# A change to a kernel

A Trainium2 kernel in raw Bass. Each change is traced through the code before it is run; then its result is given, and at the end why.

## The inputs

From the reference program:

~~~python
D_MODEL = 1024
BATCH = 1
SEQ = 256
DEPTH = 1
MEM_LEN = 256
MEM_HEADS = 4
MEM_HEAD_DIM = D_MODEL // MEM_HEADS
A_HEADS = 8
A_HEAD_DIM = 64
A_WIDTH = A_HEADS * A_HEAD_DIM
MOBA_BLOCK = 256
MOBA_TOPK = 3
B_HEADS = 4
B_QK_DIM = 64
B_V_DIM = 2 * B_QK_DIM
B_QK_WIDTH = B_HEADS * 2 * B_QK_DIM
B_WIDTH = B_HEADS * B_V_DIM
MIX_WIDTH = A_WIDTH + B_WIDTH
IN_WIDTH = 3 * A_WIDTH + 2 * B_QK_WIDTH + B_WIDTH
IN_SPLITS = [A_WIDTH, 2 * A_WIDTH, 3 * A_WIDTH, 3 * A_WIDTH + B_QK_WIDTH, 3 * A_WIDTH + 2 * B_QK_WIDTH]
N_ATT_HEADS = A_HEADS + B_HEADS
REL_BUCKETS = 32
REL_MAX_DIST = 128
D_FF = -(-8 * D_MODEL // (3 * 256)) * 256
Q_BLOCK = 128
EPS = 1e-6
NEG_INF = -1e30
DEPTH_2 = 2
N_A = DEPTH_2 // 2
N_B = DEPTH_2 - N_A
N_MEM = 256
HEAD_DIM = 64
RWKV_HEADS = 12
RWKV_DIM = RWKV_HEADS * HEAD_DIM
MEM_DIM = MEM_HEADS * HEAD_DIM
MIX_WIDTH_2 = RWKV_DIM + MEM_DIM
DECAY_LORA = 64
AAA_LORA = 64
MV_LORA = 32
GATE_LORA = 128
A_IN = RWKV_IN + MEM_DIM
MLA_HEADS = 12
def setup_inputs(seed=0):
    out = dict(first_inputs(seed))
    for name, value in second_inputs(seed + 1).items():
        if name != "x":
            out[name + "_2"] = value
    return out
def setup_inputs(seed=0):
    import zlib
    import numpy as np
    out = dict(_drawn_inputs(seed))
    spreads = {}
    factors = {'moba_out_g': 3.377,
     'diff_subln_g': 3.821,
     'cross_norm_g': 8.0,
     'mem_norm_g': 8.0,
     'ffn_norm_g': 3.448,
     'mem_norm_g_2': 8.0,
     'a_norm1_g_2': 2.951,
     'a_aaa_bias_2': 3.092,
     'a_lnx_g_2': 6.161,
     'a_lnx_b_2': 4.619,
     'a_norm2_g_2': 3.496,
     'kv_norm_g_2': 8.0,
     'kv_latent_g_2': 8.0,
     'b_norm1_g_2': 8.0,
     'b_q_norm_g_2': 8.0,
     'b_norm2_g_2': 4.796,
     'final_norm_g_2': 2.857}
    for name, (base, spread) in spreads.items():
        noise = np.random.default_rng([zlib.crc32(name.encode()), seed]).standard_normal(out[name].shape)
        drawn = base * np.exp(spread * noise) if base else spread * noise
        out[name] = __import__('jax').numpy.asarray(drawn.astype(out[name].dtype))
    for name, factor in factors.items():
        out[name] = (out[name] * factor).astype(out[name].dtype)
    return out
~~~

## The kernel

This version passes the check below. Parts that the changes do not touch are left out, as marked.

~~~python
import math
import numpy as np
import concourse.bass as bass
from concourse import mybir
F32 = mybir.dt.float32
F32R = mybir.dt.float32r
I32 = mybir.dt.int32
ACT = mybir.ActivationFunctionType
ALU = mybir.AluOpType
AX = mybir.AxisListType
P = 128
S = 256
NT = S // P
D = 1024
KT = D // P
# ... lines 16 to 19 left out
HUGE = 3e38
EPS = 1e-6
LNX_EPS = 64e-5
RING = 4
UNIT = 2048
AHEAD = 3
A_HEADS, B_HEADS, MEM_HEADS, RW_HEADS, MLA_HEADS = 8, 4, 4, 12, 12
# ... lines 27 to 36 left out
class Signal:
    def __init__(self, nc, name, step=1, **stages):
        self.sem, self.step = nc.alloc_semaphore(name), step
        self.first, self.count, at = {}, stages, 0
        for stage, n in stages.items():
            self.first[stage] = at
            at += n
    def at(self, stage, n):
        assert 0 <= n < self.count[stage], (stage, n)
        return self.sem, self.step * (self.first[stage] + n + 1)
    def all(self, stage):
        return self.at(stage, self.count[stage] - 1)
# ... lines 49 to 51 left out
    def at(self, chain, n):
        return self.chains[chain].at("all", n)
    def all(self, chain):
        return self.chains[chain].all("all")
    def of(self, chain):
        return self.chains[chain].sem
class Steps:
    def __init__(self, nc, engine, name):
        self.engine, self.sem, self.n = engine, nc.alloc_semaphore(name), 0
    def mark(self, instruction):
        instruction.then_inc(self.sem, 1)
        self.n += 1
        return self.n
    def so_far(self):
        return self.sem, self.n
# ... lines 67 to 128 left out
GAINS = {n: (i, name, w) for i, (n, name, w) in enumerate((
    ("lambda", "diff_lambda", 256), ("moba", "moba_out_g", 512), ("sub", "diff_subln_g", P), ("lat", "kv_latent_g_2", 256),
    ("q", "b_q_norm_g_2", 512)))}
CHANNEL_GAINS = {n: (KT * i, name) for i, (n, name) in enumerate((
    ("mix", "mix_norm_g"), ("cross", "cross_norm_g"), ("ffn0", "ffn_norm_g"), ("final", "final_norm_g"), ("n1", "a_norm1_g_2"),
    ("ffn1", "a_norm2_g_2"), ("kv", "kv_norm_g_2"), ("b1", "b_norm1_g_2"), ("ffn2", "b_norm2_g_2"),
    ("last", "final_norm_g_2"), ("mem", "mem_norm_g"), ("mem2", "mem_norm_g_2")))}
ATTENTIONS = {"a": (8, 1, True), "b": (4, 2, True), "c": (4, 1, False), "m0": (4, 1, False), "m1": (4, 1, False),
              "l": (12, 1, True)}
def by_tile(channels):
    return channels.rearrange("p k (u t) -> p k u t", t=P)
def backwards(channels):
    return by_tile(channels)[:, :, :, ::-1]
LATENT_TURNS = [("k", 0, 2), ("k", 1, 7), ("k", 2, 2), ("k", 3, 4), ("k", 4, 2), ("k", 5, 5), ("q", 0, 4), ("q", 1, 2), ("q", 2, 5),
# ... lines 143 to 149 stand in the diff
    def __init__(self, nc, t, out_dram, total_units):
        self.nc, self.t, self.out_dram = nc, t, out_dram
        self.units, self.of = schedule()
        self.total_units = total_units
        self.signals()
        self.memory()
    def signals(self):
# ... lines 157 to 159 left out
        iters = {n: a[0] for n, a in att.items()}
        turns = {n: len(g) for n, g in TURNS.items()}
# ... lines 162 to 186 left out
        self.rstd_done = Signal(nc, "inverse_rms", **norms)
# ... lines 188 to 206 left out
        self.ch_hi = Signal(nc, "channels_hi", **turns)
        self.ch_lo = Signal(nc, "channels_lo", **turns)
# ... lines 209 to 219 left out
        self.mem_normed = Signal(nc, "memory_rows_normed", mem=2)
# ... lines 221 to 231 left out
        self.ht_a = Signal(nc, "heads_by_act", mk0=1, mk1=1, m1=1, l=6)
        self.qk = Signal(nc, "logits_made", **heads)
        self.maxed = Signal(nc, "logits_maxed", **heads)
        self.exped = Signal(nc, "exps", **heads)
        self.inverse = Signal(nc, "inverse_sums", **iters)
        self.e_turned = Signal(nc, "exps_turned", **iters)
# ... lines 238 to 244 stand in the diff
        self.rw_signals()
    def rw_signals(self):
        nc = self.nc
        self.bias_made = nc.alloc_semaphore("bias_lines_made")
        self.line_kept = nc.alloc_semaphore("bias_lines_kept")
        self.pe_once = Signal(nc, "pe_products", mixcols=1, cols=1, up=12, squares=1, gate=3, norms=3, rk=3)
        self.pool_once = Signal(nc, "pool_made", ident=1, half=1, ones=2, blocks=1, less=2, sig0=1, reset=1, causal=1, k_rot=2)
# ... lines 252 to 254 left out
        self.dve_once = Signal(nc, "dve_made", neg=1, mixcols=1, table=1, lam=3, masks=6, cols=3, scans=6, nrm=2,
# ... lines 256 to 289 left out
    def work(self, name, kb, shape, dtype=F32):
        size = 4 * int(np.prod(shape[1:]))
        assert kb * KB + size <= self.arena_size, (name, kb * KB + size, self.arena_size)
        return self.nc.alloc_sbuf_tensor_at(name, shape, dtype, offset=int(self.arena + kb * KB))
    def memory(self):
# ... lines 295 to 301 left out
        at = nc.sbuf_base + (-nc.sbuf_base) % 64
# ... lines 303 to 313 left out
        self.ident, self.minus_half = self.sb("ident", [P, P]), self.sb("minus_half", [P, 16])
        self.cols = self.sb("cols", [P, 64])
        self.row_rstd = self.sb("row_inverse_rms", [P, 8, 2])
        self.rstd2 = self.sb("rstd2", [P, 16])
        self.stats, self.lamb = self.sb("stats", [P, 4, 8]), self.sb("lambda_", [P, 8])
# ... lines 319 to 321 left out
        self.lnx_eps, self.unit = self.sb("lnx_eps", [P, 1]), self.sb("unit", [P, C])
# ... lines 323 to 329 left out
        work = self.work
        self.ptbuf = work("weights_t", 83, [P, 2 * 512])[:, :]
        self.lbuf = work("logits", 87, [P, 2, 384])
        self.ebuf = work("exps", 90, [P, 3 * 512])[:, :]
        self.diag_at = work("inverse_rms_diagonals", 92, [P, 4, P])
        self.bank = [nc.alloc_psum_tensor(f"bank{b}", [P, 512], F32)[:, :] for b in range(8)]
# ... lines 336 to 339 left out
        self.line, self.bias = work("bias_lines", 32, [NH, RL]), work("bias", 64, [P, NH, 384])
        self.proj = work("proj", 40, [P, NT, 2 * 512])
        self.mem1 = work("mem_rows", 16, [P, NT, D])
        self.wide_masks = work("wide_masks", 0, [P, 13, P])
        self.vector_rows = work("vector_rows", 7, [P, P])
        self.lprod = work("lambda_product", 7.5, [P, 2, 64])
        self.qT = [work("qT_a", 8, [P, 4, S]), work("qT_b", 48, [P, 4, S])]
        self.kT = [work("kT_a", 12, [P, 4, S]), work("kT_b", 52, [P, 4, S])]
        self.gain_rows = work("gain_rows", 6.5, [P, P])
# ... lines 349 to 355 stand in the diff
        self.mem1_squares = work("mem1_squares", 24, [P, NT, D])
        self.cross_v, self.mem_squares = work("cross_v", 16, [P, NT, D]), work("mem_squares", 0, [P, NT, D])
        self.mem2, self.mem2_squares = work("mem2_rows", 56, [P, NT, D]), work("mem2_squares", 44, [P, NT, D])
        self.cross_kT = work("cross_kT", 8, [P, KT, S])
        self.cqT = work("cross_qT", 48, [P, KT, S])
        self.mem_kT = [work(f"mem_kT_{n}", 4 * n, [P, 2, S]) for n in range(2)]
# ... lines 362 to 371 left out
        self.kk, self.lr = work("removal_key", 68, [P, RWB, S]), work("learning_rate", 74, [P, RWB, S])
# ... lines 373 to 383 left out
        self.kb = [work("key_rows_0", 54, [P, RW]), work("key_rows_1", 57, [P, RW]), in_channels("key_rows_2", 12.25, [P, RW])]
# ... lines 385 to 435 left out
    def rstd_cols(self, stage):
        if stage in ROW_NORMS:
            return self.row_rstd[:, ROW_NORMS.index(stage), :]
        return self.ch_rstd[:, CH_NORMS.index(stage), 0:2]
# ... lines 440 to 446 left out
    def attention(self, tag):
        n, step, bias = ATTENTIONS[tag]
        spans = (P, S) if bias else (S, S)
        dv = {"b": P, "c": 256}.get(tag, 64)
        return n, step, spans, (0, spans[0]), sum(spans), dv
    def in_turn(self, tag, i):
        n, step, _ = ATTENTIONS[tag]
# ... lines 454 to 456 left out
    def logit_operands(self, tag, h, tok, k):
        span = self.attention(tag)[2][tok]
        t0 = tok * P
        if tag == "c":
            return self.cqT[:, 2 * h + k, t0:t0 + P], self.cross_kT[:, 2 * h + k, 0:span]
        if tag == "l":
            return self.q96[:, h, t0:t0 + P], self.k96[:, h, 0:span]
        q, kt = {"m0": (self.qmT, self.mem_kT[0]), "m1": (self.qmT1, self.mem_kT[1]), "a": (self.qT[0], self.kT[0]),
                 "b": (self.qT[1], self.kT[1])}[tag]
        p0 = 64 * (h % 2)
        return q[p0:p0 + 64, h // 2, t0:t0 + P], kt[p0:p0 + 64, h // 2, 0:span]
# ... lines 468 to 478 left out
        at, w = {"a": (0, 64), "b": (512, P), "c": (0, 256), "l": (0, 64)}.get(tag, (RW, 64))
# ... lines 480 to 482 left out
    def exps(self, tag, j):
        n, step, _, _, total, _ = self.attention(tag)
        size, slot = 384 if total == 384 else 512, j % (4 if step == 2 or tag == "l" else 2)
        return self.ebuf[:, slot * size:slot * size + total]
# ... lines 487 to 499 left out
    def scale_of(self, tag):
        return {"c": 0.0625, "l": float(QK) ** -0.5}.get(tag, 0.125)
# ... lines 502 to 539 left out
def tensor_program(k):
    nc, PE, bank, ident = k.nc, k.nc.tensor, k.bank, k.ident[:, :]
    def matmul(out, lhs, rhs, start, stop):
        return nc.tensor.matmul(out, lhs, rhs, start=start, stop=stop)
# ... lines 544 to 546 left out
    def turns(stage, groups, *after):
        for sem, value in after:
            PE.wait_ge(sem, value)
        for n in groups:
            tok, k0, m = TURNS[stage][n]
            b = bank[k.turn_bank(stage, n)]
            for j in range(m):
                t = nc.tensor.transpose(b[:, j * P:(j + 1) * P], k.turn_source(stage, tok, k0 + j), ident)
            t.then_inc(k.turned.sem, 1)
# ... lines 556 to 558 left out
        if (stage, n, low) not in known:
# ... lines 560 to 562 left out
        if (stage, part, kk, low) not in known:
# ... lines 564 to 572 left out
        for tok in range(NT):
# ... lines 574 to 587 left out
        low, w = PASSES[p_]
# ... lines 589 to 615 left out
    def channel_block(out, u, cols, k0, n, pitch, x, start, stop, turned=None, split=None):
        s = u % RING
        for p_, (low, w) in enumerate(PASSES):
# ... lines 619 to 627 left out
    def channel_product(name, i, x, turned=None, split=None, between=None):
        u, k0, n = k.of[name][i]
        _, _, _, _, _, width, pitch = k.units[u]
        first, final, tiles = i == 0, i == len(k.of[name]) - 1, width // P
        PE.wait_ge(k.lo_done, u + 1)
        for m_ in range(tiles):
            m = channel_block(k.product_block(name, m_), u, m_ * P, k0, n, pitch, x, first and m_ % 2 == 0,
                              final and m_ % 2 == 1, turned, split)
            if final and m_ == 1 and tiles == 4:
                m.then_inc(k.blocks.sem, 1)
            if m_ == tiles - 1:
                m.then_inc(k.used, 1)
            if between is not None:
                between(m_)
    def channel_job(name, x, turned=None, split=None):
        for i in range(len(k.of[name])):
            channel_product(name, i, x, turned, split)
# ... lines 645 to 665 left out
    def heads_turned(stage, blocks, banks=(4, 5, 6, 7), freed=()):
        for n in range(0, len(blocks), 4):
# ... lines 668 to 670 left out
            for j, (src, rows) in enumerate(blocks[n:n + 4]):
                m = nc.tensor.transpose(b[0:rows, j * P:(j + 1) * P], src, ident)
            m.then_inc(k.ht_turned.sem, 1)
    def column_blocks(src, c0, n):
        return [(src[:, tok, c0 + b * P:c0 + (b + 1) * P], P) for b in range(n) for tok in range(NT)]
    def attention(tag, between=None, after=0):
# ... lines 677 to 691 stand in the diff
                        PE.wait_ge(*(k.maxed if bias else k.exped).at(tag, h - 2))
                for tok in range(NT):
                    for h in (h0, h0 + 1):
                        lhs, rhs = k.logit_operands(tag, h, tok, 0)
                        m = matmul(bank[4 + h % 2][:, off[tok]:off[tok] + spans[tok]], lhs, rhs, True, True)
                        if tok == NT - 1:
                            m.then_inc(k.qk.sem, 1)
            if 1 <= i <= n:
                e = k.exps(tag, (i - 1) * step)
                b = bank[6 + (i - 1) % 2]
                PE.wait_ge(*(k.inverse.at(tag, i - 1) if step == 2 else k.exped.at(tag, i - 1)))
                if i >= 3:
                    PE.wait_ge(*k.pt.at(tag, i - 3))
                for c in range(0, total, P):
                    m = nc.tensor.transpose(b[:, c:c + P], e[:, c:c + P], ident)
                m.then_inc(k.e_turned.sem, 1)
            if 2 <= i < n + 2:
                j_ = i - 2
                b, pt = bank[k.values_bank(tag, j_)], k.ptbuf[:, (j_ % 2) * 512:(j_ % 2) * 512 + total]
                PE.wait_ge(*k.pt.at(tag, j_))
# ... lines 712 to 719 left out
                m.then_inc(k.pv.sem, 1)
# ... lines 721 to 736 left out
    X, M, L, Q = (k.XH, k.XL), (k.MH, k.ML), (k.LH, k.LL), (k.QH, k.QL)
    PE.wait_ge(*k.pool_once.at("ident", 0))
    warm(18, 4)
    PE.wait_ge(k.io_mix, 16)
    nc.tensor.transpose(bank[3][:, 0:KT], k.gain_rows[0:KT, :], k.ident[0:KT, 0:KT]).then_inc(k.pe_once.sem, 1)
# ... lines 742 to 751 left out
    PE.wait_ge(*k.x_gained.all("mix"))
    PE.wait_ge(*k.x_kept.all("mix"))
# ... lines 754 to 756 left out
    unit = one_unit(beside, {n: X if n[0] == "i" else M for n in beside}, "in0", {"ck0": "mem"})
    unit()
    kept("in1")
    def beside_a(i):
        if i == 4:
# ... lines 762 to 766 left out
            nc.tensor.transpose(bank[3][:, P:P + n], k.gain_rows[0:n, :], k.ident[0:n, 0:n]).then_inc(k.pe_once.sem, 1)
        if i < 7:
            unit()
        if i == 4:
            PE.wait_ge(*k.dve_once.at("cols", 1))
# ... lines 772 to 776 left out
    PE.wait_ge(*k.pt.all("a"))
    PE.wait_ge(*k.o.all("a"))
    PE.wait_ge(*k.x_gained.all("mem"))
    def beside_b(i):
        unit()
        if i in (0, 3):
            unit()
    attention("b", beside_b)
    PE.wait_ge(*k.maxed.all("b"))
    PE.wait_ge(*k.pt.all("b"))
    kept("cv1")
    turns("mixed", (0, 1), k.normed.all("moba"))
    turns("mixed", (2, 3), k.normed.all("sub"))
    channel_job("out0", k.OC["mixed"], "mixed")
    turns("mem2", (0, 1, 2, 3), (k.io_mem[1], 16))
    PE.wait_ge(*k.o.all("b"))
    channel_job("out1", k.OC["mixed"])
    PE.wait_ge(*k.x_gained.all("mem2"))
    PE.wait_ge(*k.added.at("cross", 1))
    channel_product("cq0", 0, X, split=("cross", 0))
    channel_product("cq0", 1, X, split=("cross", 0))
    PE.wait_ge(*k.added.at("cross", 3))
    channel_product("cq1", 0, X)
    mean_squares("cross")
    channel_product("cq1", 1, X)
    unit = one_unit(["kv_m0", "kv_m1"], {"kv_m0": M, "kv_m1": M}, "cq0", {"kv_m0": "mem2"})
# ... lines 803 to 820 stand in the diff
    def feed_forward(n):
        name, stage = f"ff{n}", f"ffn{n}"
        def gates_and_values(pair, i):
            u, k0, nk = k.of[name][2 * pair + i]
            par = pair % 2
            PE.wait_ge(k.lo_done, u + 1)
            for j in range(2):
                for c in range(2):
                    m = channel_block(bank[2 * par + j][:, c * S:(c + 1) * S], u, 256 * j + P * c, k0, nk, 512, X,
# ... lines 830 to 922 left out
        for sem, value in freed:
            PE.wait_ge(sem, value)
        rows = k.kcat if which == "k" else k.qr
        for j, (h, tok) in enumerate((h, tok) for h in (2 * pair, 2 * pair + 1) for tok in range(NT)):
# ... lines 927 to 953 left out
    def way_out(kk, blocks, first=False, final=False):
        i, at = divmod(kk, 4)
# ... lines 956 to 980 left out
        _, _, spans, off, total, _ = k.attention("l")
# ... lines 982 to 1032 left out
        for tok in range(NT):
# ... lines 1034 to 1047 left out
    nc, PE, bank, ident = k.nc, k.nc.tensor, k.bank, k.ident[:, :]
# ... lines 1049 to 1160 left out
        elif piece in ("values", "rhs"):
# ... lines 1162 to 1255 left out
def vector_program(k):
    nc, V, bank = k.nc, k.nc.vector, k.bank
# ... lines 1258 to 1265 left out
    def low_part(u, n):
        s, cols = u % RING, slice(n * UNIT // 4, (n + 1) * UNIT // 4)
        assert split["n"] == u
        V.wait_ge(k.hi_done, u + 1)
        low = V.tensor_tensor(k.w_lo[:, s, cols], k.w_raw[:, s, cols], k.w_hi[:, s, cols].bitcast(F32), ALU.subtract)
# ... lines 1271 to 1275 left out
        for tok in range(NT):
# ... lines 1277 to 1280 left out
    def channels_lo(stage, turns):
        hi, low = k.turn_target(stage)
        for n in turns:
            tok, k0, m = TURNS[stage][n]
            cols = (slice(None), slice(k0, k0 + m), slice(tok * P, (tok + 1) * P))
            V.wait_ge(*k.ch_hi.at(stage, n))
            V.tensor_tensor(low[cols], k.turned_blocks(stage, n), hi[cols].bitcast(F32), ALU.subtract).then_inc(k.ch_lo.sem, 1)
    def gained(stage, n, rows):
        tok, k0, m = TURNS[stage][n]
# ... lines 1290 to 1293 left out
    def gained_lo(stage, n, rows):
        hi, low = k.turn_target(stage)
        tok, k0, m = TURNS[stage][n]
        cols = (slice(None), slice(k0, k0 + m), slice(tok * P, (tok + 1) * P))
# ... lines 1298 to 1338 left out
        hi, low = k.split_target(stage, part)
        V.wait_ge(*k.x_hi.at(stage, KT * part + b))
        V.scalar_tensor_tensor(out=low[:, b, :], in0=k.x[:, b, :], scalar=k.split_gain(stage, part, b), in1=hi[:, b, :].bitcast(F32),
                               op0=ALU.mult, op1=ALU.subtract).then_inc(k.x_lo.sem, 1)
# ... lines 1343 to 1380 left out
    def attention(tag, between=None, finish=None):
        n, step, spans, off, total, dv = k.attention(tag)
        bias = ATTENTIONS[tag][2]
        def stat(j):
            return k.stats[:, j % 4, :]
        def inverse(i):
            h = i * step
            for j in range(h, h + step):
                V.wait_ge(*k.exped.at(tag, j))
# ... lines 1390 to 1392 left out
            if step == 1:
                r.then_inc(k.inverse.sem, 1)
                return
            V.wait_ge(*k.dve_once.all("lam"))
            V.wait_ge(*k.dve.so_far())
            k.dve.mark(V.tensor_scalar(stat(h + 1)[:, 6:8], stat(h + 1)[:, 4:6], k.lamb[:, 5:6], None, ALU.mult))
            E, E1 = k.exps(tag, h), k.exps(tag, h + 1)
            for tok in range(NT):
                a, z = off[tok], off[tok] + spans[tok]
                V.wait_ge(*k.dve.so_far())
                k.dve.mark(V.tensor_scalar(E1[:, a:z], E1[:, a:z], stat(h + 1)[:, 6 + tok:7 + tok], None, ALU.mult))
                V.wait_ge(*k.dve.so_far())
# ... lines 1405 to 1408 left out
            r.then_inc(k.inverse.sem, 1)
        def maxima(heads):
            for h in heads:
                V.wait_ge(*k.qk.at(tag, h))
                b, scale = bank[4 + h % 2], k.scale_of(tag)
                if h >= 4 and step == 1:
                    V.wait_ge(*k.o.at(tag, h - 4))
                if bias:
                    if h >= 2:
                        V.wait_ge(*k.exped.at(tag, h - 2))
# ... lines 1419 to 1422 left out
                    for tok in range(NT):
                        cols = slice(off[tok], off[tok] + spans[tok])
                        r = V.tensor_tensor_reduce(out=k.lbuf[:, h % 2, cols], in0=b[:, cols], in1=k.head_bias(tag, h)[:, cols],
                                                   scale=-scale, scalar=HUGE, op0=ALU.add, op1=ALU.min,
                                                   accum_out=stat(h)[:, tok:tok + 1])
                        if tok == 0:
                            k.dve.mark(r)
                    r.then_inc(k.maxed.sem, 1)
                    continue
                for tok in range(NT):
                    r = V.tensor_reduce(out=stat(h)[:, tok:tok + 1], in_=b[:, off[tok]:off[tok] + spans[tok]], axis=AX.X,
# ... lines 1434 to 1445 stand in the diff
                inverse(i)
            if 1 <= i <= n and step == 1:
                inverse(i - 1)
            if 2 <= i < n + 2 and step == 1:
                j = i - 2
                V.wait_ge(*k.pv.at(tag, j))
                V.wait_ge(*k.inverse.at(tag, j))
                V.tensor_tensor(k.head_out(tag, j), bank[k.values_bank(tag, j)][:, 0:NT * dv].rearrange("p (t d) -> p t d", t=NT),
                                stat(j)[:, 4:6].unsqueeze(2).to_broadcast((P, NT, dv)), ALU.mult).then_inc(k.o.sem, 1)
# ... lines 1455 to 1479 left out
    V.tensor_tensor(k.w_lo[:, 0, 0:1024], k.w_raw[:, 0, 0:1024], k.w_hi[:, 0, 0:1024].bitcast(F32), ALU.subtract).then_inc(k.first_lo, 1)
    V.wait_ge(k.hi_done, 1)
    V.tensor_tensor(k.w_lo[:, 0, 1024:UNIT], k.w_raw[:, 0, 1024:UNIT], k.w_hi[:, 0, 1024:UNIT].bitcast(F32),
                    ALU.subtract).then_inc(k.lo_done, 1)
# ... lines 1484 to 1487 left out
    V.tensor_tensor(k.tab_lo[:, :], k.tab[:, :], k.tab_hi[:, :].bitcast(F32), ALU.subtract).then_inc(k.dve_once.sem, 1)
# ... lines 1489 to 1499 left out
    V.tensor_reduce(out=k.lamb[:, 0:2], in_=k.lprod[:, :, :], axis=AX.X, op=ALU.add).then_inc(k.dve_once.sem, 1)
# ... lines 1501 to 1504 left out
    unit = one_unit(["in2", "in3", "in4", "in5", "ck0", "ck1", "cv0", "cv1"],
                    lambda name: (heads_kept if name in BY_CHANNELS else rows_of)(name))
    unit()
    def beside_a(i):
        if i == 4:
# ... lines 1510 to 1513 left out
            V.wait_ge(*k.pe_once.at("cols", 0))
            n = KT * len(CHANNEL_GAINS)
            V.tensor_copy(k.cols[:, 0:ROWS_LOADED], bank[3][:, 0:ROWS_LOADED]).then_inc(k.dve_once.sem, 1)
            V.tensor_copy(k.gcols[:, KT:n], bank[3][:, P + KT:P + n]).then_inc(k.dve_once.sem, 1)
            V.wait_ge(*k.dve_once.at("cols", 1))
# ... lines 1519 to 1537 left out
    def head_norm(i):
        V.wait_ge(*k.gain_loaded("sub"))
        for tok in range(NT):
            rows = k.xn[:, tok, 512 + P * i:640 + P * i]
            V.wait_ge(*k.rstd_done.at("sub", 2 * i + tok))
            V.scalar_tensor_tensor(out=rows, in0=rows, scalar=k.rstd2[:, 2 * i + tok:2 * i + tok + 1], in1=k.gain_of("sub"),
                                   op0=ALU.mult, op1=ALU.mult).then_inc(k.normed.sem, 1)
    attention("b", beside_b, head_norm)
    channels_lo("mixed", (0, 1, 2, 3))
    residual_job("out0", 0)
    gained_split("mem2", k.MG)
# ... lines 1549 to 1551 left out
    sum_blocks("cross")
    heads_kept("cq0")
    mean_squares("cross")
    product("cq1", 0)
    product("cq1", 1)
    heads_kept("cq1")
    def memory_values(name):
        n = int(name[-1])
        for tok in range(NT):
            V.wait_ge(*k.rows_a.at(name, tok))
# ... lines 1562 to 1569 stand in the diff
    def feed_forward(n):
        name, stage = f"ff{n}", f"ffn{n}"
        R = k.R[:, 0:1, :].to_broadcast((P, 2, S))
        def pairs(b):
            return bank[b][:, :].rearrange("p (k t) -> p k t", k=2)
        for pair in range(NPAIR):
# ... lines 1576 to 1594 left out
            V.tensor_tensor(k.HL[:, par, :, :], k.values[:, par, :, :], k.HH[:, par, :, :].bitcast(F32),
                            ALU.subtract).then_inc(k.hid_lo.sem, 1)
# ... lines 1597 to 1609 left out
        V.scalar_tensor_tensor(out=k.x[:, b, :], in0=k.x[:, b, :], scalar=k.gain_cols("final", b), in1=k.R[:, 0, :], op0=ALU.mult,
                               op1=ALU.mult).then_inc(k.x1.sem, 1)
# ... lines 1612 to 1614 left out
    V.wait_ge(*k.dve.so_far())
# ... lines 1616 to 1618 left out
    V.wait_ge(*k.dve.so_far())
    k.dve.mark(V.tensor_scalar(around, angle, 1.0 / (2 * math.pi), magic, ALU.mult, ALU.add))
    V.wait_ge(*k.dve.so_far())
    k.dve.mark(V.tensor_scalar(around, around, magic, None, ALU.subtract))
    src = angle
    for part in (6.28125, 0.0019350051879882812, 2 * math.pi - 6.28125 - 0.0019350051879882812):
        V.wait_ge(*k.dve.so_far())
        k.dve.mark(V.scalar_tensor_tensor(out=red, in0=around, scalar=-part, in1=src, op0=ALU.mult, op1=ALU.add))
# ... lines 1627 to 1654 left out
        for tok in range(NT):
# ... lines 1656 to 1690 left out
    def latent_attention():
        _, _, spans, off, total, _ = k.attention("l")
        high, low = k.OC["bmix"]
        def stat(j):
            return k.stats[:, j % 4, :]
        for i in range(MLA_HEADS + 4):
            if i < MLA_HEADS:
# ... lines 1698 to 1702 left out
                for tok in range(NT):
                    cols = slice(off[tok], off[tok] + spans[tok])
                    r = V.tensor_tensor_reduce(out=k.lbuf[:, i % 2, cols], in0=bank[4 + i % 2][:, cols], in1=k.causal[:, cols],
                                               scale=-k.scale_of("l"), scalar=HUGE, op0=ALU.add, op1=ALU.min,
                                               accum_out=stat(i)[:, tok:tok + 1])
# ... lines 1708 to 1712 left out
            if 1 <= i <= MLA_HEADS:
# ... lines 1714 to 1717 left out
                E = k.exps("l", j)
                for tok in range(NT):
                    cols = slice(off[tok], off[tok] + spans[tok])
# ... lines 1721 to 1747 left out
    nc, V, bank, sh = k.nc, k.nc.vector, k.bank, k.sh
    rB, kB = sh[:, 0:RWB, :], sh[:, RWB:2 * RWB, :]
    kk, lr, cs, ar = k.kk, k.lr, k.cs, k.ar
# ... lines 1751 to 1758 left out
        at = SHIFTED.index(b)
# ... lines 1760 to 1788 left out
        V.tensor_tensor_scan(out=cs[:, b, :, :].rearrange("p c t -> p (c t)"), data0=k.reset[:, :, :].rearrange("p c t -> p (c t)"),
                             data1=k.sig[:, b, :, :].rearrange("p c t -> p (c t)"), initial=0.0, op0=ALU.mult,
                             op1=ALU.add).then_inc(k.dve_once.sem, 1)
# ... lines 1792 to 1802 left out
        V.scalar_tensor_tensor(out=kk[:, b, :], in0=kB[:, b, :], scalar=k.col("a_k_k_2", b),
                               in1=bank[4 + b // 2][:, b % 2 * S:(b % 2 + 1) * S], op0=ALU.mult, op1=ALU.mult).then_inc(k.dve_once.sem, 1)
# ... lines 1805 to 1830 left out
        k.dve.mark(V.scalar_tensor_tensor(out=removals(half), in0=of_chunks(kk, half), scalar=-1.0, in1=decays(k.down, half, 0),
                                          op0=ALU.mult, op1=ALU.mult))
# ... lines 1833 to 1928 left out
        elif piece in ("rhs", "u") and n >= 2:
# ... lines 1930 to 1957 left out
    V, made = k.nc.vector, k.bank[5][made_side(n, 1), 0:RWB * C].rearrange("p (b v) -> p b v", b=RWB)
# ... lines 1959 to 1966 left out
def scalar_program(k):
    nc, A, bank = k.nc, k.nc.scalar, k.bank
# ... lines 1969 to 1978 left out
    def squares(stage, rows, width, junk=None):
        for tok in range(NT):
            A.activation((k.xn if junk is None else junk)[:, tok, 0:width], rows[:, tok, 0:width], ACT.Square,
                         scale=float(width) ** -0.5, accum_out=k.rstd_cols(stage)[:, tok:tok + 1]).then_inc(k.squares.sem, 1)
    def channels_hi(stage, turns):
        high, _ = k.turn_target(stage)
        for n in turns:
            tok, k0, m = TURNS[stage][n]
            A.wait_ge(*k.turned.at(stage, n))
            A.activation(high[:, k0:k0 + m, tok * P:(tok + 1) * P],
                         k.turned_blocks(stage, n), ACT.Copy).then_inc(k.ch_hi.sem, 1)
    def gained_hi(stage, gained, groups=(0, 1, 2, 3)):
        high, _ = k.turn_target(stage)
        for n in groups:
            tok, k0, m = TURNS[stage][n]
            cols = (slice(None), slice(k0, k0 + m), slice(tok * P, (tok + 1) * P))
# ... lines 1995 to 2000 left out
    def rows_of(name):
# ... lines 2002 to 2004 left out
        if norm is not None:
            A.wait_ge(*k.rstd_done.all(norm))
        for c in range(0, width, 512):
            w = min(512, width - c)
            A.activation(k.job_rows(name, 1)[:, c:c + w], bank[banks[per + c // 512]][:, 0:w], ACT.Copy,
                         scale=1.0 if norm is None else k.rstd_cols(norm)[:, 1:2]).then_inc(k.rows_a.sem, 1)
    def heads_kept(name):
        A.wait_ge(*k.blocks.at(name, 0))
        A.activation(k.job_heads(name, 0), k.product_bank(name, 0).rearrange("p (k t) -> p k t", k=2), ACT.Copy).then_inc(k.kept_a.sem, 1)
# ... lines 2014 to 2016 left out
        elif name not in BY_CHANNELS:
# ... lines 2018 to 2022 left out
    def split_hi(stage, part, b):
        high, _ = k.split_target(stage, part)
        A.activation(high[:, b, :], k.x[:, b, :], ACT.Copy, scale=k.split_gain(stage, part, b)).then_inc(k.x_hi.sem, 1)
# ... lines 2026 to 2036 left out
    def broadcast(stage):
        n = 2 if stage == "n1" else 1
        A.wait_ge(*k.r_made.all(stage))
        A.activation(k.R[:, 0:n, :], bank[7][:, 0:n * S].rearrange("p (k t) -> p k t", k=n), ACT.Copy).then_inc(k.r_kept.sem, 1)
    def heads_copied(stage, n, dst, rows=P):
        A.wait_ge(*k.ht_turned.at(stage, n))
        A.activation(dst, bank[k.heads_bank(stage, n)][0:rows, :].rearrange("p (k t) -> p k t", k=2), ACT.Copy).then_inc(k.ht_a.sem, 1)
    def attention(tag, between=None, finish=None):
        n, step, spans, off, total, dv = k.attention(tag)
        bias = ATTENTIONS[tag][2]
        def exponentials(heads):
            for h in heads:
                L = k.lbuf[:, h % 2, 0:total] if bias else bank[4 + h % 2][:, 0:total]
                E, stat = k.exps(tag, h), k.stats[:, h % 4, :]
                A.wait_ge(*k.maxed.at(tag, h))
                if step == 1 and h >= 2:
                    A.wait_ge(*k.e_turned.at(tag, h - 2))
                if step == 2 and h // 2 >= 2:
                    A.wait_ge(*k.e_turned.at(tag, h // 2 - 2))
# ... lines 2056 to 2062 stand in the diff
                e.then_inc(k.exped.sem, 1)
        for i in range(n + 2 + (finish is not None)):
            exponentials(k.in_turn(tag, i)[0])
            if 1 <= i <= n:
                A.wait_ge(*k.e_turned.at(tag, i - 1))
                if i >= 3:
                    A.wait_ge(*k.pv.at(tag, i - 3))
                at = ((i - 1) % 2) * 512
                made, kept = bank[6 + (i - 1) % 2][:, 0:total], k.ptbuf[:, at:at + total]
                if tag == "b":
                    made, kept = made.rearrange("p (c t) -> p c t", t=P)[:, :, ::-1], kept.rearrange("p (c t) -> p c t", t=P)
                A.activation(kept, made, ACT.Copy).then_inc(k.pt.sem, 1)
            exponentials(k.in_turn(tag, i)[1])
            if 2 <= i < n + 2 and step == 2:
                A.wait_ge(*k.pv.at(tag, i - 2))
                A.activation(k.head_out(tag, i - 2), bank[2 + i % 2][:, 0:NT * dv].rearrange("p (t d) -> p t d", t=NT),
                             ACT.Copy).then_inc(k.o.sem, 1)
            if finish is not None and i >= 3:
                finish(i - 3)
            if between is not None and i < n + 2:
                between(i)
# ... lines 2084 to 2100 left out
    A.activation(k.w_hi[:, 0, 0:1024], k.w_raw[:, 0, 0:1024], ACT.Copy).then_inc(k.first_hi, 1)
    A.wait_ge(k.loaded[0], 16)
    A.activation(k.w_hi[:, 0, 1024:UNIT], k.w_raw[:, 0, 1024:UNIT], ACT.Copy).then_inc(k.hi_done, 1)
# ... lines 2104 to 2107 left out
    A.activation(k.tab_hi[:, :], k.tab[:, :], ACT.Copy).then_inc(k.act_once.sem, 1)
    A.activation(k.hot_r[:, :], k.hot[:, :], ACT.Copy, scale=8.0).then_inc(k.act_once.sem, 1)
    for n, (tok, k0, m) in enumerate(TURNS["mix"]):
        A.activation(k.x[:, k0:k0 + m, tok * P:(tok + 1) * P], bank[4 + n][:, :].rearrange("p (k t) -> p k t", k=m),
                     ACT.Copy).then_inc(k.x_kept.sem, 1)
# ... lines 2113 to 2116 left out
    A.activation(k.line[:, :], bank[2][0:NH, 0:RL], ACT.Copy).then_inc(k.line_kept, 1)
# ... lines 2118 to 2122 left out
    for tag, h0, h1 in (("a", 0, A_HEADS), ("b", A_HEADS, NH)):
        for tile, (at, n) in enumerate(((P, P), (0, S))):
            skew = bass.AP(k.toep.tensor, at + h0 * RL, [[1, P], [RL, h1 - h0], [1, n]])
            nc.scalar.dma_start(k.bias[:, h0:h1, tile * P:tile * P + n], skew).then_inc(k.io_bias[tag], 16)
# ... lines 2127 to 2129 left out
    A.activation(k.lamb[:, 2:4], k.lamb[:, 0:2], ACT.Exp).then_inc(k.act_once.sem, 1)
    unit = one_unit(["in2", "in3", "in4", "in5", "ck0", "ck1", "cv0", "cv1"], kept_of)
    unit()
    def beside_a(i):
# ... lines 2134 to 2138 left out
        if i == 5:
            for tok in range(NT):
                A.wait_ge(*k.rstd_done.at("mem", tok))
                A.activation(k.mem1[:, tok, :], k.mem1[:, tok, :], ACT.Copy,
                             scale=k.rstd_cols("mem")[:, tok:tok + 1]).then_inc(k.mem_normed.sem, 1)
# ... lines 2144 to 2152 left out
    def head_norm(i):
        A.wait_ge(*k.o.at("b", i))
        for tok in range(NT):
            at = slice(512 + P * i, 640 + P * i)
            A.activation(k.mem_squares[:, tok, at], k.xn[:, tok, at], ACT.Square, scale=float(P) ** -0.5,
                         accum_out=k.rstd2[:, 2 * i + tok:2 * i + tok + 1]).then_inc(k.squares.sem, 1)
    attention("b", beside_b, head_norm)
    channels_hi("mixed", (0, 1, 2, 3))
    residual_job("out0", 0)
    A.wait_ge(k.io_mem[1], 16)
    gained_hi("mem2", k.MG)
    product("out1", 0)
    product("out1", 1)
    squares("mem2", k.mem2, D, k.mem2_squares)
# ... lines 2167 to 2173 left out
    def memory_keys(name):
        n = int(name[-1])
        A.wait_ge(*k.rstd_done.all("mem2"))
        for tok in range(NT):
            A.wait_ge(*(k.tok0.at(name, 0) if tok == 0 else (k.used, k.of[name][-1][0] + 1)))
# ... lines 2179 to 2188 stand in the diff
        name, stage = f"ff{n}", f"ffn{n}"
        for pair in range(NPAIR):
            par, u = pair % 2, k.of[name][2 * pair][0]
            hi(u + AHEAD)
            hi(u + 1 + AHEAD)
# ... lines 2194 to 2200 left out
            A.activation(k.HH[:, par, :, :], k.values[:, par, :, :], ACT.Copy).then_inc(k.hid_hi.sem, 1)
# ... lines 2202 to 2204 left out
    for b in range(KT):
        A.activation(k.sq["n1_2"][:, b, :], k.x[:, b, :], ACT.Square, scale=k.gain_cols("final", b)).then_inc(k.ch_squares.sem, 1)
# ... lines 2207 to 2263 left out
    def latent_attention():
        _, _, spans, off, total, _ = k.attention("l")
        for i in range(MLA_HEADS + 3):
            if i < MLA_HEADS:
# ... lines 2268 to 2270 left out
                for tok in range(NT):
                    cols = slice(off[tok], off[tok] + spans[tok])
                    e = A.activation(k.exps("l", i)[:, cols], k.lbuf[:, i % 2, cols], ACT.Exp, bias=k.stats[:, i % 4, tok:tok + 1],
                                     scale=-1.0, accum_out=k.stats[:, i % 4, 2 + tok:3 + tok])
# ... lines 2275 to 2289 left out
                A.activation(k.OC["bmix"][0][:, n, :], bank[2 + n % 2][:, 0:S], ACT.Copy).then_inc(k.pair_hi.sem, 1)
# ... lines 2291 to 2302 left out
    for half in range(2):
        A.wait_ge(*k.last_turned.at("last", half))
        A.activation(k.xn[:, 1, 512 * half:512 * half + 512], bank[2 + half][:, :], ACT.Copy,
                     scale=k.rstd_cols("last")[:, 1:2]).then_inc(k.last_rows_a.sem, 1)
def recurrence_scalar(k, attention, product, hi, split):
    A, bank, sh = k.nc.scalar, k.bank, k.sh
# ... lines 2309 to 2324 left out
    for b in range(RWB):
        A.wait_ge(*k.pe_once.at("up", 2 * b))
        A.activation(k.sig[:, b, :, 1:C + 1], bank[4 + b % 2][:, 0:S].rearrange("p (c t) -> p c t", c=NC), ACT.Sigmoid,
                     bias=k.col("a_decay_bias_2", b)).then_inc(k.act_once.sem, 1)
# ... lines 2329 to 2418 left out
    A = k.nc.scalar
# ... lines 2420 to 2436 left out
        for tok in range(NT):
            power(stage, tok, k.rstd_cols(stage)[:, tok:tok + 1], EPS)
    def diagonals(stage, j, rstd):
        for tok in range(NT):
# ... lines 2441 to 2523 left out
        for tok in range(NT):
# ... lines 2525 to 2556 left out
    for tok in range(NT):
# ... lines 2558 to 2571 left out
        cols = slice(512 * half, 512 * half + 512)
        for tok, rows in enumerate((k.last_rows_v, k.last_rows_a)):
# ... lines 2574 to 2608 left out
    return np.stack(masks, axis=1).astype(np.float32)
# ... lines 2610 to 2659 left out
~~~

## The check

Each version is built for the chip and then run in the instruction-level simulator with its race detector on. The run must end, and the outputs must be finite and agree with the reference within bounds. A version can fail by a data race, a semaphore race, a deadlock, NaN or inf, wrong values, a read of memory that it has not written, or a refusal by the build. The simulator fills memory that was never written with NaN and refuses most reads of bytes that still belong to an earlier tile. The race detector takes semaphore waits and drains, with what follows from them, as order. Queue order serves between TensorE's matmuls and transposes, except in the row-tile case below; on another engine it does not order a compute instruction's write after an earlier compute instruction's read, whatever the distance. It also counts as data races, when nothing orders them, two engines on one PSUM bank and 32-partition quadrant, reads included; two matmuls from different row tiles of one tiling mode into one bank and quadrant; and two Pool instructions in which different Q7 cores both read or both write the same 16 partitions, the cores being counted from each operand's start partition. A wait on an engine's compute instruction covers its earlier compute instructions. Most reads of SBUF or PSUM bytes last written under another tensor's name are refused, padding included.

## Change 1, to the kernel above

~~~diff
--- before.py
+++ after.py
@@ -143,7 +143,7 @@
                 ("q", 3, 4), ("q", 4, 6), ("q", 5, 7)]
 QUERY_PARTS = [(0, 5), (5, 10), (10, 12)]
 FULL = [(0, 0, 4), (1, 0, 4), (0, 4, 4), (1, 4, 4)]
-TURNS = {"mix": FULL, "mem": FULL, "mixed": FULL, "mem2": FULL, "oc": FULL, "lat": [(0, 0, 2), (1, 0, 2)],
+TURNS = {"mix": FULL, "mem": FULL, "mixed": FULL, "mem2": FULL, "lat": [(0, 0, 2), (1, 0, 2)],
          "qlat": [(0, 0, 4), (1, 0, 4)], "bmix": [(0, 6, 2), (1, 6, 2)]}
 SPLITS = {"cross": 1, "ffn0": 1, "n1": 1, "ffn1": 1, "kvb": 2, "ffn2": 1}
 class Kernel:
@@ -238,7 +238,9 @@
         self.pt = Signal(nc, "weights_t", **iters)
         self.pv = Signal(nc, "values_weighed", **iters)
         self.o = Signal(nc, "heads_out", **iters)
-        self.weighed = Signal(nc, "exps_normed", l=MLA_HEADS)
+        self.weighed = Signal(nc, "exps_normed", c=4, l=MLA_HEADS)
+        self.cross_hi = Signal(nc, "cross_heads_hi", c=4)
+        self.cross_lo = Signal(nc, "cross_heads_lo", c=4)
         self.pair_made = Signal(nc, "head_pairs_made", l=MLA_HEADS // 2)
         self.pair_hi = Signal(nc, "head_pairs_hi", l=MLA_HEADS // 2)
         self.pair_lo = Signal(nc, "head_pairs_lo", l=MLA_HEADS // 2)
@@ -349,7 +351,8 @@
         self.MH, self.ML = work("mem_channels_hi", 24, [P, KT, S], F32R), work("mem_channels_lo", 32, [P, KT, S], F32R)
         self.MG = work("mem_channels_gained", 32, [P, KT, S])
         self.OC = {n: (work(f"{n}_channels_hi", kb, [P, KT, S], F32R), work(f"{n}_channels_lo", kb + 8, [P, KT, S], F32R))
-                   for n, kb in (("mixed", 64), ("oc", 8), ("bmix", 33))}
+                   for n, kb in (("mixed", 64), ("bmix", 33))}
+        self.OC["oc"] = (work("oc_channels_hi", 40, [P, KT, S], F32R), work("oc_channels_lo", 72, [P, KT, S], F32R))
         self.OC["amix"] = (work("amix_channels_hi", 36, [P, KT, S], F32R), work("amix_channels_lo", 60, [P, KT, S], F32R))
         self.sq = {n: work(f"squares_{n}", kb, [P, KT, S]) for n, kb in (
             ("cross", 0), ("ffn0", 24), ("n1", 8), ("n1_2", 16), ("ffn1", 8), ("kvb", 24), ("ffn2", 24), ("last", 24))}
@@ -677,15 +680,7 @@
         n, step, spans, off, total, dv = k.attention(tag)
         bias = ATTENTIONS[tag][2]
         for i in range(n + 2 + after):
-            if i < n and tag in ("c", "l"):
-                if i >= 2:
-                    PE.wait_ge(*(k.maxed if bias else k.exped).at(tag, i - 2))
-                for tok in range(NT):
-                    for kk in range(2 if tag == "c" else 1):
-                        lhs, rhs = k.logit_operands(tag, i, tok, kk)
-                        m = matmul(bank[4 + i % 2][:, off[tok]:off[tok] + spans[tok]], lhs, rhs, kk == 0, tag != "c" or kk == 1)
-                m.then_inc(k.qk.sem, 1)
-            elif i < n and (step == 2 or i % 2 == 0):
+            if i < n and (step == 2 or i % 2 == 0):
                 h0 = i * step
                 for h in (h0, h0 + 1):
                     if h >= 2:
@@ -803,18 +798,51 @@
     unit()
     kept("cq1")
     PE.wait_ge(*k.ms_kept.all("cross"))
-    attention("c", lambda i: unit() if i else None)
-    PE.wait_ge(*k.exped.all("c"))
-    PE.wait_ge(*k.pt.all("c"))
-    turns("oc", (0, 1, 2, 3), k.o.all("c"))
+    def cross_logits(h):
+        if h >= 2:
+            PE.wait_ge(*k.exped.at("c", h - 2))
+        for tok in range(NT):
+            for kk in range(2):
+                lhs, rhs = k.logit_operands("c", h, tok, kk)
+                m = matmul(bank[4 + h % 2][:, tok * S:(tok + 1) * S], lhs, rhs, kk == 0, kk == 1)
+        m.then_inc(k.qk.sem, 1)
+    def cross_exps_turned(h):
+        PE.wait_ge(*k.weighed.at("c", h))
+        if h >= 2:
+            PE.wait_ge(*k.pt.at("c", h - 2))
+        e = k.exps("c", h)
+        for c in range(0, NT * S, P):
+            m = nc.tensor.transpose(bank[6 + h % 2][:, c:c + P], e[:, c:c + P], ident)
+        m.then_inc(k.e_turned.sem, 1)
+    def cross_values(h):
+        PE.wait_ge(*k.pt.at("c", h))
+        if h >= 2:
+            PE.wait_ge(*k.cross_lo.at("c", h - 2))
+        pt = k.ptbuf[:, (h % 2) * 512:(h % 2) * 512 + NT * S].rearrange("p (t j c) -> p t j c", t=NT, j=2)
+        for b in range(2):
+            for j in range(2):
+                m = matmul(bank[2 + h % 2][:, b * S:(b + 1) * S].rearrange("p (t c) -> p t c", t=NT),
+                           k.cross_v[:, j, 256 * h + P * b:256 * h + P * (b + 1)], pt[:, :, j, :], j == 0, j == 1)
+        m.then_inc(k.pv.sem, 1)
+    for i in range(5):
+        if i < 4:
+            cross_logits(i)
+        if i:
+            cross_exps_turned(i - 1)
+        if i >= 2:
+            cross_values(i - 2)
+        if 1 <= i < 4:
+            unit()
     kept("kv_m0")
     kept("kv_m1")
+    PE.wait_ge(*k.exped.all("c"))
     for n in range(2):
-        PE.wait_ge(*k.ch_hi.at("oc", n))
-        PE.wait_ge(*k.ch_lo.at("oc", n))
         heads_turned(f"mk{n}", [(k.mk_rows[n][:, tok, b * P:(b + 1) * P], P) for b in range(2) for tok in range(NT)], (4 + n,))
-    PE.wait_ge(*k.o.all("c"))
-    channel_job("co0", k.OC["oc"], "oc")
+    cross_values(3)
+    PE.wait_ge(*k.cross_lo.at("c", 1))
+    channel_product("co0", 0, k.OC["oc"])
+    PE.wait_ge(*k.cross_lo.at("c", 3))
+    channel_product("co0", 1, k.OC["oc"])
     channel_job("co1", k.OC["oc"])
     PE.wait_ge(*k.ht_a.all("mk0"))
     PE.wait_ge(*k.ht_a.all("mk1"))
@@ -1434,12 +1462,7 @@
                                         op=ALU.max, negate=True)
                     k.dve.mark(r)
                 V.wait_ge(*k.dve.so_far())
-                if tag == "c":
-                    V.wait_ge(*k.rstd_done.all("cross"))
-                    r = V.tensor_tensor(stat(h)[:, 0:2], stat(h)[:, 0:2], k.rstd_cols("cross"), ALU.mult)
-                else:
-                    r = V.tensor_scalar(stat(h)[:, 0:2], stat(h)[:, 0:2], scale, None, ALU.mult)
-                r.then_inc(k.maxed.sem, 1)
+                V.tensor_scalar(stat(h)[:, 0:2], stat(h)[:, 0:2], scale, None, ALU.mult).then_inc(k.maxed.sem, 1)
         for i in range(n + 2 + (finish is not None)):
             maxima(k.in_turn(tag, i)[0])
             if i < n and step == 2:
@@ -1562,8 +1585,40 @@
             V.tensor_scalar(k.mem_v[n][:, tok, :], bank[tok][:, 256:512], k.rstd_cols("mem2")[:, tok:tok + 1], None,
                             ALU.mult).then_inc(k.rows_v.sem, 1)
     unit = one_unit(["kv_m0", "kv_m1"], memory_values)
-    attention("c", lambda i: unit())
-    channels_lo("oc", (0, 1, 2, 3))
+    def cross_maxima(h):
+        stat = k.stats[:, h, :]
+        V.wait_ge(*k.qk.at("c", h))
+        for tok in range(NT):
+            k.dve.mark(V.tensor_reduce(out=stat[:, tok:tok + 1], in_=bank[4 + h % 2][:, tok * S:(tok + 1) * S], axis=AX.X, op=ALU.max,
+                                       negate=True))
+        V.wait_ge(*k.dve.so_far())
+        V.wait_ge(*k.rstd_done.all("cross"))
+        V.tensor_tensor(stat[:, 0:2], stat[:, 0:2], k.rstd_cols("cross"), ALU.mult).then_inc(k.maxed.sem, 1)
+    def cross_exps_normed(h):
+        stat, E = k.stats[:, h, :], k.exps("c", h)
+        V.wait_ge(*k.exped.at("c", h))
+        V.reciprocal(stat[:, 4:6], stat[:, 2:4]).then_inc(k.inverse.sem, 1)
+        V.wait_ge(*k.inverse.at("c", h))
+        for tok in range(NT):
+            cols = slice(tok * S, (tok + 1) * S)
+            r = V.tensor_scalar(E[:, cols], E[:, cols], stat[:, 4 + tok:5 + tok], None, ALU.mult)
+            if tok == 0:
+                k.dve.mark(r)
+        r.then_inc(k.weighed.sem, 1)
+    def cross_heads_lo(h):
+        high, low = k.OC["oc"]
+        V.wait_ge(*k.cross_hi.at("c", h))
+        V.tensor_tensor(low[:, 2 * h:2 * h + 2, :], bank[2 + h % 2][:, :].rearrange("p (k t) -> p k t", k=2),
+                        high[:, 2 * h:2 * h + 2, :].bitcast(F32), ALU.subtract).then_inc(k.cross_lo.sem, 1)
+    for i in range(7):
+        if i < 4:
+            cross_maxima(i)
+        if 1 <= i < 5:
+            cross_exps_normed(i - 1)
+        if i >= 3:
+            cross_heads_lo(i - 3)
+        if i < 5:
+            unit()
     residual_job("co0", 0)
     residual_job("co1", 4)
     sum_blocks("ffn0")
@@ -2056,7 +2111,7 @@
                 for tok in range(NT):
                     e = A.activation(E[:, off[tok]:off[tok] + spans[tok]], L[:, off[tok]:off[tok] + spans[tok]], ACT.Exp,
                                      bias=stat[:, tok:tok + 1],
-                                     scale=-1.0 if bias else k.rstd_cols("cross")[:, tok:tok + 1] if tag == "c" else k.scale_of(tag),
+                                     scale=-1.0 if bias else k.scale_of(tag),
                                      accum_out=stat[:, 2 + tok:3 + tok])
                     if tok == 0:
                         k.act.mark(e)
@@ -2179,10 +2234,40 @@
             A.activation(k.mk_rows[n][:, tok, :], bank[tok][:, 0:256], ACT.Copy,
                          scale=k.rstd_cols("mem2")[:, tok:tok + 1]).then_inc(k.rows_a.sem, 1)
     unit = one_unit(["kv_m0", "kv_m1"], memory_keys)
-    attention("c", lambda i: unit())
-    channels_hi("oc", (0, 1, 2, 3))
+    def cross_exps(h):
+        E, stat = k.exps("c", h), k.stats[:, h, :]
+        A.wait_ge(*k.maxed.at("c", h))
+        if h >= 2:
+            A.wait_ge(*k.e_turned.at("c", h - 2))
+        for tok in range(NT):
+            cols = slice(tok * S, (tok + 1) * S)
+            e = A.activation(E[:, cols], bank[4 + h % 2][:, cols], ACT.Exp, bias=stat[:, tok:tok + 1],
+                             scale=k.rstd_cols("cross")[:, tok:tok + 1], accum_out=stat[:, 2 + tok:3 + tok])
+            if tok == 0:
+                k.act.mark(e)
+        e.then_inc(k.exped.sem, 1)
+    def cross_exps_kept(h):
+        A.wait_ge(*k.e_turned.at("c", h))
+        if h >= 2:
+            A.wait_ge(*k.pv.at("c", h - 2))
+        at = (h % 2) * 512
+        A.activation(k.ptbuf[:, at:at + NT * S], bank[6 + h % 2][:, :], ACT.Copy).then_inc(k.pt.sem, 1)
+    def cross_heads_hi(h):
+        A.wait_ge(*k.pv.at("c", h))
+        A.activation(k.OC["oc"][0][:, 2 * h:2 * h + 2, :], bank[2 + h % 2][:, :].rearrange("p (k t) -> p k t", k=2),
+                     ACT.Copy).then_inc(k.cross_hi.sem, 1)
+    for i in range(5):
+        if i < 4:
+            cross_exps(i)
+        if i:
+            cross_exps_kept(i - 1)
+        if i >= 3:
+            cross_heads_hi(i - 3)
+        unit()
     for n in range(2):
         heads_copied(f"mk{n}", 0, k.mem_kT[n][:, :, :])
+    cross_heads_hi(2)
+    cross_heads_hi(3)
     residual_job("co0", 0)
     residual_job("co1", 4)
     def feed_forward(n):
~~~

### Trace

1. Hunks in order.
- `TURNS` loses `"oc"`, so `turned`, `ch_hi` and `ch_lo` lose four counts.
- Signals: `weighed` gains `c=4`; `cross_hi` and `cross_lo` are new. The `pv` and `o` lines stay as `Signal(nc, ..., **iters)`.
- `OC["oc"]` moves to arena KB 40-48 (high) and 72-80 (low).
- PE `attention` loses its "c"/"l" logits branch.
- PE cross section: logits in banks 4/5, transposes in 6/7, values in 2/3, `kv` units between them, then a split `co0`.
- DVE `attention` loses the "c" scaling. New `cross_maxima`, `cross_exps_normed` and `cross_heads_lo` replace the call.
- ACT `attention` loses the "c" scale. New `cross_exps`, `cross_exps_kept` and `cross_heads_hi` replace the call.

2. Shapes and values. `cross_values(h)` uses `k.cross_v[:, j, 256*h+P*b : ...]` as stationary (K = 128 memory tokens, M = 128 channels) and `pt[:, :, j, :]` as moving, giving output [128, 2, 128]. `ptbuf` for a head holds four blocks at 0, 128, 256, 384, being (tok 0, j 0), (tok 0, j 1), (tok 1, j 0), (tok 1, j 1). The view `(t j c)` matches. The output is channel-major, columns b*256 + t*128 + c, so the bank viewed as `(k t)` with k=2 lands in `high[:, 2*h:2*h+2, :]`. For h=3 that is blocks 6 and 7 of 8. Values are consistent.

3. Accumulation. For each b, j=0 starts and j=1 adds, all in one bank. b=0 closes before b=1 starts, so the bit clear at b=1 harms nothing. In `cross_logits`, tok 0 likewise closes before tok 1.

4. Are the normalised exponentials ordered? Head 0: ACT increments `exped`. DVE waits, writes 4:6 and increments `inverse`, waits for it, scales E and increments `weighed` on the last instruction. PE waits `weighed`, transposes, and increments `e_turned`. ACT writes `ptbuf` after `e_turned.at("c", 0)`. Head 2 overwrites E slot 0 after `e_turned.at("c", 0)` and bank 6 after `pt.at("c", 0)`. Each reuse has a wait.

5. Do the cross loops themselves end? PE trip 2 issues logits 2 (after `exped` 0), transposes 1 (after `weighed` 1) and values 0 (after `pt` 0). Trip 4 issues transposes 3, then values 2 after `cross_lo` 0. DVE gives `cross_lo` 0 in trip 3, after `cross_hi` 0 from ACT trip 3, after `pv` 0. PE then needs `kept("kv_m1")` and `exped` 3, both reachable. `cross_values(3)` needs `pt` 3 (ACT trip 4) and `cross_lo` 1 (DVE trip 4, ACT trip 4). ACT does `heads_copied` for mk0 and mk1, whose transposes precede `cross_values(3)` on PE, so no circle shows.

6. `co0`: the first unit is 2048/512 = 4 blocks, i.e. heads 0 and 1, behind `cross_lo` 1. The second is behind `cross_lo` 3. `cross_lo` follows `cross_hi`, so both halves are covered. The banks of `product_block("co0", ...)` are in left-out lines.

7. New memory. Bytes 40-48 overlap `proj` and half of `mem2_squares` (44-52); 72-80 was `mixed` low. `mixed` is last read by `out1`, ahead of the `cross` chain that PE waits on. `mem2_squares` is ACT junk written before `rstd_done` of "mem2", which ACT waits on in `memory_keys`. Placement of `mk_rows` and `mem_v` is left out, so no claim is made. Both oc tensors are written under their own names before `co0` reads them.

8. Count the increments per chain. A `Signal` has one semaphore for all stages, and `at` returns `self.first[stage] + n + 1`. A stage that is declared but not incremented therefore shifts the targets of every later stage up by its count. In the cross code, `qk`, `maxed`, `exped`, `inverse`, `e_turned`, `pt` and `pv` each get four increments. `weighed` gets four. What of `o`?

9. Before, the "c" increments of `o` came from the DVE line `V.tensor_tensor(k.head_out(tag, j), ...).then_inc(k.o.sem, 1)` inside `attention("c", ...)`. That call is gone. The replacements increment `cross_hi` and `cross_lo`; none touches `k.o.sem`. Yet `self.o = Signal(nc, "heads_out", **iters)` is untouched. Could `iters` lack "c"? The old code ran `k.o.all("c")`, which looks up `count["c"]`, and the lines building `iters` are unchanged, so "c" is there with `ATTENTIONS["c"][0]` = 4.

10. Could "c" lie after "m0" and "m1" in the order? In the old code `mem_kT[0]` and `mem_kT[1]`, which m0 and m1 need, were written by `heads_copied` only after `attention("c", ...)`. The old `k.o.all("c")` had to pass before that, so "c" comes before both. Declared order is a 8, b 4, c 4, m0 4, m1 4. Then `o.at("m0", 0)` asks for 8+4+4+1 = 17 and `o.all("m0")` for 20. After the change the semaphore stands at 12 before m0 and 16 after all four m0 heads. `o.all("m1")` asks for 24 with 20 reached.

11. Does anything wait on `o` for m0 or m1? `V.wait_ge(*k.o.at(tag, h - 4))` needs h >= 4, so not for four heads. The PE lines before the value matmuls and the recurrence lines that read the memory heads are left out. However, `head_out` for m0/m1 is written by DVE with `o` as its only increment, and values banks and later head reads on PE or ACT need that completion. A wait by `o` is the shown pattern for the a and b attentions (`k.o.all("a")`, `k.o.all("b")`). Such a wait at 17 to 20 inside or right after m0 blocks PE or ACT, and m1 cannot then supply the missing four.

12. Weighing: the cross section traces clean in values, order and bank reuse on the printed lines. The missing four increments of `heads_out` are certain on every schedule, and starve the first later wait on that semaphore. The only reservation is that those waits stand in unprinted lines. The forecast is a hang in the m0 or m1 attention or its consumer.

Verdict before the run: it deadlocks (chance of passing: 8 in 100).

### Result

The version deadlocked.

~~~text
DeadlockException: Deadlock detected!
simulate(): machine quiescent with 21 timeline(s) still parked — deadlock:
  Core 0: DVE waits for PE, PE waits for DVE.
  Core 0: DVE is stuck at I-10721 (EventSemaphore, just before kernel.py:1476): values_weighed (Sem175) is 17 and must be >= 18. PE I-4417 (Matmult, kernel.py:546) would add 1, but comes 3 instructions after I-4414, where PE is stuck; 6 more instructions would add to it.
  Core 0: PE is stuck at I-4414 (Matmult, kernel.py:546): heads_out (Sem176) is 13 and must be >= 17. DVE I-10722 (TensorTensor, kernel.py:1476) would add 1, but comes 1 instruction after I-10721, where DVE is stuck; 6 more instructions would add to it.
  Core 0: ACT is stuck at I-12552 (EventSemaphore, just before kernel.py:2129): exps_turned (Sem173) is 19 and must be >= 20. PE I-4423 (Matmult, kernel.py:701) would add 1, but comes 8 instructions after I-4414, where PE is stuck; 16 more instructions would add to it.
  Core 0: PL is stuck at I-13434 (DMACopy, kernel.py:2512): y_out (Sem223) is 0 and must be >= 5. DVE I-10978 (TensorTensor, kernel.py:2005) would add 1, but comes 145 instructions after I-10721, where DVE is stuck; 4 more instructions would ad
~~~

## Trying a fix

Steps 9 to 11 found it: `heads_out` at 13 is eight, four and one m0 increment, while 17 still counts four for "c". PE I-4414 starves; DVE, ACT and PL follow (PL's line is cut). `self.o` must declare no "c" stage, since `cross_lo` now serves it.

~~~diff
--- before.py
+++ after.py
@@ -238,5 +238,5 @@
         self.pt = Signal(nc, "weights_t", **iters)
         self.pv = Signal(nc, "values_weighed", **iters)
-        self.o = Signal(nc, "heads_out", **iters)
+        self.o = Signal(nc, "heads_out", **{tag: count for tag, count in iters.items() if tag != "c"})
         self.weighed = Signal(nc, "exps_normed", c=4, l=MLA_HEADS)
         self.cross_hi = Signal(nc, "cross_heads_hi", c=4)
~~~

Without the "c" stage `o.at("m0", 0)` asks for 13, which the message shows reached, and m1 starts at 17. The other chain counts of the cross section match their increments. Two risks remain: a left-out line that still names "c" on `o` would raise a KeyError, and the first unit of `co0` starts after `cross_lo` 1 only, so its banks, chosen in left-out lines, may still be in use. A pass is more likely than not. Chance of passing: 83 in 100.

The patched version passed the check.

The run confirms that every executed wait on `heads_out` is now met and that no executed line asks `o` for a "c" stage; it shows no bank fault in `co0`. The patched version was not run on a chip. The patch cures the fault: it removes only a reservation that nothing fills, adds no wait and gives up nothing of the change. The printed lines show no other place to mend.

## Why change 1 failed

`Signal` gives all stages one semaphore, and `at` returns `self.step * (self.first[stage] + n + 1)`, so a count reserved for one stage offsets the targets of all later ones. The rule comes from the code. Before the change, the DVE branch of `attention("c", ...)` supplied the reserved four. A chip would hang too: the Trainium skill's page on debugging hangs lists unsatisfiable semaphore waits as a usual cause, and the increments of `heads_out` that remain come from DVE instructions stopped behind this wait.

The trace in hindsight. The forecast was right. Steps 8 to 10 decided it, and the message confirms the declared order by its 17. The 16 and 20 of step 10 are what the instructions would supply if nothing blocked; in the run the count stops at 13, since PE blocks after m0 head 0. Step 11 inferred the wait from left-out lines; the result settles that it stands on PE at a matmul, inside m0. The patched version keeps the cross section as traced in steps 2 to 7, so in simulation those doubts are closed, including the banks of `co0` that step 6 left open.

To carry over. When a stage's instructions are replaced and stages share one counting semaphore, compare each declared stage count with the increments that remain, even for signals whose declaration the diff leaves alone, because later stages' targets are offset by it.
